# A change to a kernel

A Trainium2 kernel in raw Bass. Each change is traced through the code before it is run; then its result is given, and at the end why.

## The inputs

From the reference program:

~~~python
D_MODEL = 1024
BATCH = 1
SEQ = 512
DEPTH = 2
GRID_W = 64
CTX_LEN = 256
EPS = 1e-6
N_MOD = 6
F32 = jnp.float32
SSD_HEADS = 8
SSD_HEAD_DIM = 64
SSD_INNER = SSD_HEADS * SSD_HEAD_DIM
SSD_GROUPS = 2
SSD_STATE = 64
SSD_CONV_W = 3
SSD_CHUNK = 128
SSD_CONV_DIM = SSD_INNER + 2 * SSD_GROUPS * SSD_STATE
DIFF_HEADS = 4
DIFF_QK_DIM = 32
DIFF_V_DIM = 2 * DIFF_QK_DIM
DIFF_INNER = DIFF_HEADS * DIFF_V_DIM
MLA_HEADS = 4
MLA_Q_LORA = 192
MLA_KV_LORA = 128
MLA_NOPE = 64
MLA_ROPE = 32
MLA_V = 64
MLA_INNER = MLA_HEADS * MLA_V
MIX_WIDTH = SSD_INNER + DIFF_INNER + MLA_INNER
SSD_COLS = 2 * SSD_INNER + 2 * SSD_GROUPS * SSD_STATE + 2 * SSD_HEADS
DIFF_COLS = 3 * DIFF_HEADS * DIFF_V_DIM
MLA_COLS = MLA_Q_LORA + MLA_KV_LORA + MLA_ROPE
IN_COLS = SSD_COLS + DIFF_COLS + MLA_COLS
N_EXPERTS = 16
EC_CAPACITY = 2
EXPERT_FF = 1024
ROPE_BASE = 10000.0
Q_BLOCK = 128
kernel_name = 'hybrid_ssd_diffattn_mla_ecmoe_dit'
~~~

The reference program's inputs, by name, type and shape:

~~~text
x: float32 [1, 512, 1024]
c: float32 [1, 1024]
ctx: float32 [1, 256, 1024]
c_ctx: float32 [1024]
ada_w: float32 [2, 1024, 6144]
ada_b: float32 [2, 6144]
norm_mix_pre: float32 [2, 1024]
norm_mix_post: float32 [2, 1024]
norm_ffn_pre: float32 [2, 1024]
norm_ffn_post: float32 [2, 1024]
w_in: float32 [2, 1024, 2416]
ssd_conv_w: float32 [2, 3, 768]
ssd_conv_b: float32 [2, 768]
ssd_a_log: float32 [2, 2, 8]
ssd_dt_bias: float32 [2, 2, 8]
ssd_d: float32 [2, 8]
ssd_norm: float32 [2, 512]
diff_lam_q1: float32 [2, 32]
diff_lam_k1: float32 [2, 32]
diff_lam_q2: float32 [2, 32]
diff_lam_k2: float32 [2, 32]
diff_subln: float32 [2, 64]
mla_q_norm: float32 [2, 192]
mla_w_q_up: float32 [2, 192, 384]
mla_kv_norm: float32 [2, 128]
mla_w_kv_up: float32 [2, 128, 512]
w_out: float32 [2, 1024, 1024]
router_w: float32 [2, 1024, 16]
router_b: float32 [2, 16]
w_gate: float32 [2, 16, 1024, 1024]
w_up: float32 [2, 16, 1024, 1024]
w_down: float32 [2, 16, 1024, 1024]
~~~

## The kernel

This version passes the check below. Parts that the changes do not touch are left out, as marked.

~~~python
import math
from contextlib import ExitStack
import numpy as np
import concourse.bass as bass
from concourse import mybir
ALU = mybir.AluOpType
ACT = mybir.ActivationFunctionType
F32 = mybir.dt.float32
U32 = mybir.dt.uint32
AX_X = mybir.AxisListType.X
P = 128
D = 1024
KD = D // P
DEPTH = 2
CTX, SEQ, GRID_W = 256, 512, 64
TOK = CTX + SEQ
NT = TOK // P
CT = CTX // P
# ... lines 19 to 22 left out
CONV_T = (SI + 2 * SG * SN) // P
DH, DQ, DV = 4, 32, 64
MH, MQL, MKL, MN, MR, MV = 4, 192, 128, 64, 32, 64
MQK = MN + MR
# ... lines 27 to 32 left out
NE, FF = 16, 1024
CAP_L, CAP_C = 2 * SEQ // NE, 2 * CTX // NE
BLK = 512
# ... lines 36 to 40 left out
K_ID, K_TRU, K_TRL, K_ROT, K_ONE = (i * P for i in range(5))
K_COS = 5 * P
K_SIN = K_COS + SEQ
K_EPS = K_SIN + SEQ
K_MAP = K_EPS + 1
K_TWO = K_MAP + 4
K_SEG = K_TWO + 2
K_GRP = K_SEG + 7
K_ROW = K_GRP + SG
K_END = K_ROW + 3
R_ADAB, R_MPRE, R_FPRE, R_MPOST, R_FPOST = 0, 48, 56, 64, 72
R_CW, R_CB, R_QN, R_KVN, R_SN, R_SUB, R_C = 80, 98, 104, 106, 107, 111, 112
B_ALOG, B_DTB, B_DSK, B_RB, B_LAM, B_END = 0, 16, 32, 40, 56, 184
# ... lines 54 to 82 left out
    for i, base in enumerate((CTX, CTX + SEQ // 2)):
# ... lines 84 to 89 left out
def query_tiles(l):
    return list(range(NT)) if l < DEPTH - 1 else list(range(CT, NT))
def spans(t):
    return ((0, CTX),) if t < CT else ((0, 512), (512, TOK))
def stored(l):
    return sum(len(query_tiles(i)) for i in range(l + 1))
# ... lines 96 to 101 left out
def job_plan():
    at, n = {}, 0
    for l in range(DEPTH):
        q = len(query_tiles(l))
        for name, c in [("par", 1), ("ada0", 4), ("h", NT),
                        ("qk", 4), ("rot", 4), ("v", 2), ("datt", 4 * DH * q),
                        ("mla", 3), ("ada1", 4), ("mlaT", 3), ("mq", MH), ("mrot", MH + 1), ("mk", MH), ("mv", 2),
                        ("matt", 3 * MH * q),
                        ("ada2", 4), ("xbc", CONV_T), ("cum", 1), ("acT", 2), ("z0", 1), ("xT", NT),
                        ("gm", 2), ("rb", 1), ("tail", 3 * q), ("lg", 1), ("aT", 1), ("idx", 1),
                        ("gf", 2)]:
            at[l, name] = n
            n += c
    return at
def att_job(base, maps, n, u, kind, m=0):
    def start(i):
        return base + maps + i * (maps + 1) + max(0, i - 1)
    if kind == "score":
        return base + m if u == 0 else start(u - 1) + m
# ... lines 121 to 126 stand in the diff
        order += [("mix", c + 1)] * (c + 1 < n) + [("out", c)] + [("turn", c - 2)] * (c >= 2)
# ... lines 128 to 157 left out
def expert_turns(b):
# ... lines 159 to 164 stand in the diff
    def tile(self, j):
        return self.ps[j % NSLOT]
    def fill(self, j):
        return self.s_full[j % NSLOT], 1
    def free(self, j):
        return self.s_free[j % NSLOT], 1
    def filled(self, j, turn=0):
        return self.s_full[j % NSLOT], turn + (j // NSLOT + 1)
    def freed(self, j, turn=0):
        return self.s_free[j % NSLOT], turn + (j // NSLOT + 1)
    def empty(self, j, turn=0):
        return (self.s_free[j % NSLOT], turn + j // NSLOT) if j >= NSLOT else self.first
class Tally:
    def __init__(self):
        self.n = {}
    def next(self, sem, k=1):
        self.n[sem.name] = self.n.get(sem.name, 0) + k
        return sem, self.n[sem.name]
# ... lines 183 to 189 stand in the diff
        def sem(name):
            return ctx.enter_context(nc.semaphore(name))
        ring = [sb(f"ring{i}", KD * BLK) for i in range(RING)]
        X = sb("resid", NT * D)
        K = sb("const", K_END)
        wqu = sb("w_q_up", DEPTH * 2 * MH * MQK)
        wkv = sb("w_kv_up", DEPTH * MH * (MN + MV))
        wrt = sb("w_router", DEPTH * KD * NE)
        pack = sb("pack", DEPTH * P)
        par = sb("par", DEPTH * P)
        rowp = sb("rowp", DEPTH * B_END)
        sc = sb("silu_c", KD * 32)
        mrow = [sb(f"mod_rows{i}", BLK) for i in range(2)]
        mraw = sb("mod_raw", 96)
# ... lines 204 to 207 left out
        dummy = sb("mark", 8)
        ssum, rstd = sb("ssum", 64), sb("rstd", 64)
# ... lines 210 to 213 left out
        A = sb("arena", arena_cols)
        ps = [ctx.enter_context(nc.psum_tensor(f"ps{i}", [P, 1024], F32)) for i in range(NSLOT)]
        ring_full = [sem(f"ring_full{i}") for i in range(RING)]
        half_used = sem("half_used")
        s_load, s_x, s_late = sem("first_loads"), sem("residual_loads"), sem("late_loads")
        s_out, s_zero, s_dtw = sem("out_stored"), sem("pack_zeroed"), sem("dt_columns")
        s_xst, x_back = sem("residual_stored"), [sem(f"residual_back{t}") for t in range(NT)]
        J = Slots(ps, [sem(f"ps_full{i}") for i in range(NSLOT)], [sem(f"ps_free{i}") for i in range(NSLOT)],
                  (s_load, 16 * N_FIRST))
        dve_step, act_step = sem("dve_step"), sem("act_step")
        dve_ph, act_ph, pool_ph = sem("dve_phase"), sem("act_phase"), sem("pool_phase")
        S = {n: sem(n) for n in [
            "silu_ready", "mod_rows", "xn_ready", "h_ready", "lam_dots", "lam_exps", "qk_roped", "q_split",
            "negmax", "prob_ready", "o_ss", "o_rstd", "lat_ss", "lat_rstd", "lat_scaled", "kr_ready", "kr_all",
# ... lines 228 to 234 stand in the diff
            "gu_ctx", "gu_lat", "hid_turned", "hid_ctx_turned", "rows_turned", "down_lat", "down_ctx", "blocks_used",
            "silu_ctx", "silu_lat", "hid_ctx", "hid_lat", "hidT_lat", "hidT_ctx", "rows_mod", "y_lat", "y_ctx"]}
        extra_full = [sem(f"extra_full{i}") for i in range(EXTRA)]
        s_fzero, s_hst = sem("sum_rows_zeroed"), sem("rows_stored")
# ... lines 239 to 241 left out
        def kc(c, n=P):
            return K[:, c:c + n]
        ident, ones, eps = kc(K_ID), kc(K_ONE), K[:, K_EPS:K_EPS + 1]
        def Xt(t):
            return X[:, t * D:(t + 1) * D]
# ... lines 247 to 249 left out
        def view(ap, **kw):
            (k, n), = kw.items()
            return ap.rearrange(f"p ({k} n) -> p {k} n", **{k: n})
        def spread(ap, n, axis, shape):
            return ap.unsqueeze(axis).to_broadcast(shape)
        hT = view(ar(0, KD * TOK), k=KD)
# ... lines 256 to 258 left out
        xn = [ar(a1 + i * D, D) for i in range(2)]
        junk = ar(a1 + 2 * D, D)
# ... lines 261 to 268 left out
        QT, KT = view(ar(a1, MH * TOK), h=MH), view(ar(a1 + MH * TOK, MH * TOK), h=MH)
# ... lines 270 to 280 left out
        XC = 640 + SG
        XB = view(xr(0, CONV_T * TOK), m=CONV_T)
# ... lines 283 to 290 left out
        SB, BC = view(ar(a6, 1024), h=SH), ar(a6 + 1024, TOK)
# ... lines 292 to 306 left out
        Fa = view(ar(NT * D, NT * D), t=NT)
# ... lines 308 to 314 left out
        slots, rows, nearer_ = ar(16352, 6 * 48), ar(16640, 3 * NE), ar(16688, NE)
        GBf = [ar(b1 + i * D, D) for i in range(2)]
        diagf = [view(ar(b1 + (2 + i) * D, D), k=KD) for i in range(2)]
        sq_f = ar(b1 + 4 * D, D)
        par_l = [par[:, l * P:(l + 1) * P] for l in range(DEPTH)]
        row_l = [rowp[:, l * B_END:(l + 1) * B_END] for l in range(DEPTH)]
        mod3 = mod[:, :].rearrange("p (m s) -> p m s", s=2)
        cA, cF, cGm, cGf = (coef[:, 16 * i:16 * i + 16].rearrange("p (k s) -> p k s", s=2) for i in range(4))
# ... lines 323 to 326 left out
        sum_hbm = [nc.dram_tensor(f"expert_sums{l}", (TOK, D), F32).ap() for l in range(DEPTH)]
        x_hbm = nc.dram_tensor("residual", (TOK, D), F32).ap()
# ... lines 329 to 340 left out
        zero = A[:, arena_cols - 256:arena_cols]
        row_no, row_gate = small[:, 0:32].bitcast(U32), small[:, 32:64]
        BLOCKS, LET_GO = expert_blocks()
        def expert_block(l, n):
            b, turn = n % XRING, n // XRING + 1
            if b < RING:
                return ring[b], ring_full[b], 16 * (block_base(l) // RING + PRE_BLOCKS // RING + turn)
            return extra[b - RING], extra_full[b - RING], 16 * (l * expert_turns(b) + turn)
# ... lines 349 to 361 stand in the diff
                    return
                if 7 <= b < 15:
                    sp.wait_ge(half_used, l * 12 + b - 2)
# ... lines 365 to 369 left out
                name, k = {4: ("qk", 3), 5: ("v", 1), 6: ("mla", 2), 15: ("xbc", 3),
# ... lines 371 to 410 stand in the diff
                srcs = [aw[:, :, b * BLK:(b + 1) * BLK] for b in range(4)]
                srcs += [wi[:, :, c:c + n] for c, n in ((COL_QK, 512), (COL_V, 256), (COL_MLA, MLA_COLS))]
                srcs += [aw[:, :, b * BLK:(b + 1) * BLK] for b in range(4, 12)]
# ... lines 414 to 440 stand in the diff
                        sp.wait_ge(*let_go(l - 1, [n for n in range(6 * NE) if n % XRING == b][-1]))
                    sp.dma_start(ringv(jl + b)[:, :, 0:src.shape[2]], src).then_inc(ring_full[(jl + b) % RING], 16)
# ... lines 443 to 462 left out
        def _(pool):
# ... lines 464 to 468 left out
            def phase():
                pool.memset(dummy[0:1, 0:1], 0.0).then_inc(pool_ph, 1)
                for s in (pool_ph, dve_ph, act_ph):
                    pool.wait_ge(*g.next(s))
# ... lines 473 to 480 left out
            def add_rows(l, e):
# ... lines 482 to 491 left out
                if ctx_on:
# ... lines 493 to 500 stand in the diff
                    pool.tensor_copy(KT[MN:MQK, h, :], KT[MN:MQK, 0, :]).then_inc(S["kr_all"], 1)
# ... lines 502 to 532 left out
                    src = x_hbm[tiles, :] if l else (T["ctx"][0, tiles, :] if t < CT
                                                     else T["x"][0, (t - CT) * P:(t - CT + 1) * P, :])
# ... lines 535 to 550 left out
                if l + 1 < DEPTH:
                    for i, t in enumerate(q):
# ... lines 553 to 562 stand in the diff
                for s in (act_ph, dve_ph, pool_ph):
                    act.wait_ge(*a.next(s))
            def log_exp_table():
                act.preload_act_table_set("natural_log_exp_and_others")
            def rsqrt(dst, src, n_feat, signal):
                act.activation(dst, src, ACT.Ln, bias=eps, scale=1.0 / n_feat).then_inc(act_step, 1)
                act.wait_ge(*a.next(act_step))
                act.activation(dst, dst, ACT.Exp, scale=-0.5).then_inc(signal, 1)
# ... lines 571 to 573 left out
            def square(t, junk_):
                act.activation(junk_, Xt(t), ACT.Square, accum_out=ssum[:, 56 + t:57 + t]).then_inc(act_step, 1)
                act.wait_ge(*a.next(act_step))
            def latent_norms():
                act.wait_ge(*a.next(S["lat_ss"]))
                act.activation(rstd[:, 0:NT], ssum[:, 0:NT], ACT.Ln, bias=eps, scale=1.0 / MQL)
                act.activation(rstd[:, 8:8 + NT], ssum[:, 8:8 + NT], ACT.Ln, bias=eps, scale=1.0 / MKL).then_inc(act_step, 1)
# ... lines 581 to 606 stand in the diff
                act.wait_ge(*a.next(act_step))
                act.activation(rstd[:, r], rstd[:, r], ACT.Exp, scale=-0.5).then_inc(act_step, 1)
# ... lines 609 to 628 stand in the diff
# ... lines 629 to 648 left out
            for l in range(DEPTH):
                def jb(n):
                    return JOB[l, n]
                rw, pc, q = row_l[l], par_l[l], query_tiles(l)
# ... lines 653 to 671 stand in the diff
# ... lines 672 to 674 left out
                    copy_out(QK[:, m, c:TOK], J.tile(jb("qk") + m)[:, c:TOK], jb("qk") + m, scale=DQ ** -0.5 if m < 2 else 1.0)
                def split_queries(h):
                    for m in range(2):
                        i = 2 * (h % 2) + m
                        act.activation(QS[:, i, tq:TOK], QK[:, h // 2, tq:TOK], ACT.Copy,
                                       scale=K[:, K_MAP + i:K_MAP + i + 1]).then_inc(S["q_split"], 1)
# ... lines 681 to 821 left out
                def normed(i):
                    act.wait_ge(*a.next(S["x_ready"]))
                    square(q[i], rn)
                    residual_rstd(q[i], q[i] + 1)
                    norm_tile(htok[:, q[i], :], q[i])
# ... lines 827 to 882 left out
                for t in q:
# ... lines 884 to 901 stand in the diff
            dve.wait_ge(s_load, 16 * N_FIRST)
            TT = dve.tensor_tensor
            def phase():
# ... lines 905 to 916 stand in the diff
# ... lines 917 to 938 left out
            def parameters(l):
# ... lines 940 to 944 left out
                for i in range(2):
                    dve.tensor_scalar(fac[:, 4 + i:5 + i], pc[:, R_SUB:R_SUB + 1], 1.0 - LINIT[l], None, ALU.mult)
# ... lines 947 to 953 stand in the diff
                dve.wait_ge(*v.next(dve_step))
            def coefficients(l, which):
                for dst, m0, col, one in which:
                    ins = dve.scalar_tensor_tensor(dst, mod3[:, m0:m0 + 8, :], one,
                                                   par_l[l][:, col:col + 8].unsqueeze(2).to_broadcast([P, KD, 2]),
                                                   ALU.add, ALU.mult)
# ... lines 960 to 967 stand in the diff
                rw, pc, q = row_l[l], par_l[l], query_tiles(l)
                nq, t0 = len(q), q[0]
# ... lines 970 to 980 stand in the diff
# ... lines 981 to 1033 left out
                R = slice(MN, MQK)
# ... lines 1035 to 1052 left out
                def mla_finish(u, h, t, j):
                    dve.tensor_scalar(matt[:, t, 256 + h * MV:256 + (h + 1) * MV], J.tile(j)[:, 0:MV],
                                      rcol[:, 2 * (u % 2):2 * (u % 2) + 1], None, ALU.mult).then_inc(*J.free(j))
                attend(l, jb("matt"), 1, MH, mla_weigh, mla_finish)
                phase()
                if l == 0:
                    dve.wait_ge(s_fzero, 16 * NT)
                TT(view(dts[0], t=NT), view(DTV, t=NT),
                   rw[:, B_DTB:B_DTB + 16].unsqueeze(1).to_broadcast([P, NT, 16]), ALU.add).then_inc(dve_step, 1)
                dve.wait_ge(*v.next(dve_step))
                dve.scalar_tensor_tensor(dts[1], dts[0], -1.0, dts[0], ALU.mult, ALU.min).then_inc(S["dt_neg"], 1)
                dve.wait_ge(*v.next(S["dt_exp"]))
                dve.tensor_scalar(dts[2], dts[1], 1.0, None, ALU.add).then_inc(S["dt_w"], 1)
# ... lines 1066 to 1086 left out
                dve.tensor_scalar(dts[1], DTV, 1e-30, None, ALU.max).then_inc(S["dt_floor"], 1)
                dve.wait_ge(*v.next(S["dt_log"]))
                dve.tensor_scalar(dts[1], dts[1], -1.0, None, ALU.mult).then_inc(S["log_ready"], 1)
# ... lines 1090 to 1123 left out
                for t in q:
                    ins = TT(view(Y[:, t, :], h=SH), view(XT[:, t, 0:SI], h=SH),
# ... lines 1126 to 1132 stand in the diff
                def nearer(i):
# ... lines 1134 to 1180 left out
                        dve.tensor_copy(HS[d], ps[3][:, 768:1024]).then_inc(S["rec_out"], 1)
# ... lines 1182 to 1351 left out
                if l + 1 < DEPTH:
                    dve.wait_ge(s_late, 16 * N_LATE)
# ... lines 1354 to 1369 stand in the diff
            pe.wait_ge(s_load, 16 * N_FIRST)
            mm = pe.matmul
            def phase(n):
                for s in (dve_ph, act_ph, pool_ph):
                    pe.wait_ge(*w_.next(s, n))
# ... lines 1375 to 1386 stand in the diff
            def token_major(j, w, tiles, n, stride):
                pe.wait_ge(*J.empty(j))
# ... lines 1389 to 1394 left out
            def turn_tile(j, src, n=KD):
                pe.wait_ge(*J.empty(j))
                o = J.tile(j)
                for k in range(n):
                    ins = pe.transpose(o[:, k * P:(k + 1) * P], src(k), ident)
                ins.then_inc(*J.fill(j))
            def attention(l, heads, base, maps, score, P_of, PT_of, v_of):
# ... lines 1402 to 1424 left out
                for u in range(n):
# ... lines 1426 to 1429 left out
                              n_keys(units[u][1]) // P)
# ... lines 1431 to 1455 stand in the diff
                o = J.tile(j)
                for hf in range(2):
# ... lines 1458 to 1469 stand in the diff
                wb, q = block_base(l), query_tiles(l)
# ... lines 1471 to 1489 stand in the diff
                    pe.wait_ge(*J.empty(j))
# ... lines 1491 to 1534 left out
                R = slice(MN, MQK)
# ... lines 1536 to 1700 left out
                pe.wait_ge(S["rec_out"], r0 + 2 * NT)
# ... lines 1702 to 1708 stand in the diff
                pe.wait_ge(*J.empty(j))
                for k in range(KD):
                    mm(J.tile(j)[0:NE, 0:2], wr[:, k, :], mod3[:, 24 + k, :], start=k == 0, stop=False)
                mm(J.tile(j)[0:NE, 0:2], row_l[l][0:1, B_RB:B_RB + NE], ones[0:1, 0:2], start=False, stop=True)\
# ... lines 1713 to 1882 left out
                phase(1)
# ... lines 1884 to 1890 stand in the diff
          'mla_kv_norm', 'mla_w_kv_up', 'w_out', 'router_w', 'router_b', 'w_gate', 'w_up', 'w_down']
def kernel(**inputs):
# ... lines 1893 to 1895 left out
    arrays, T = {}, {}
# ... lines 1897 to 1900 left out
        T[name] = nc.dram_tensor("in_" + name, arrays["in_" + name].shape, F32, kind="ExternalInput").ap()
# ... lines 1902 to 1905 left out
~~~

## The check

Each version is built for the chip and then run in the instruction-level simulator with its race detector on. The run must end, and the outputs must be finite and agree with the reference within bounds. A version can fail by a data race, a semaphore race, a deadlock, NaN or inf, wrong values, a read of memory that it has not written, or a refusal by the build. The simulator fills memory that was never written with NaN and refuses most reads of bytes that still belong to an earlier tile.

## Change 1, to the kernel above

~~~diff
--- before.py
+++ after.py
@@ -121,6 +121,10 @@
     if kind == "turn":
         return start(u) + (maps if u + 1 < n else 0)
     return base + n * (maps + 2) - 1 if u == n - 1 else att_job(base, maps, n, u + 1, "turn") + 1
+def ada_job(l, part, b):
+    return JOBS[l, f"ada{part}"] + b + (NT if l == 0 and part == 0 and b >= 2 else 0)
+def turn_job(t):
+    return JOBS[0, "h"] - 2 + t
 def tail_job(base, n, kind, i):
     order = [("mix", 0)]
     for c in range(n):
@@ -159,6 +163,7 @@
     return len([n for n in range(6 * NE) if n % XRING == b])
 def block_base(l):
     return l * RING * (PRE_BLOCKS // RING + expert_turns(0))
+JOBS = job_plan()
 class Slots:
     def __init__(self, ps, s_full, s_free, first):
         self.ps, self.s_full, self.s_free, self.first = ps, s_full, s_free, first
@@ -183,7 +188,7 @@
 N_PACK, N_ROWS, N_UPS = 17, 8, 4
 N_FIRST, N_LATE = 1 + N_PACK + N_ROWS, N_UPS + (DEPTH - 1) * (N_PACK + N_ROWS + N_UPS)
 def build(nc, T, out):
-    JOB = job_plan()
+    JOB = JOBS
     with ExitStack() as ctx:
         def sb(name, cols, dt=F32):
             return ctx.enter_context(nc.sbuf_tensor(name, [P, cols], dt))
@@ -228,7 +233,7 @@
             "q_roped", "conv_mid", "xbc_ready", "dt_exp", "dt_w", "dt_ln", "neg_a", "la_ready",
             "dt_neg", "turned_cums", "spread_cums", "decayed",
             "cb_full", "cb_out", "seg_full_f", "seg_full_b", "seg_out_f", "seg_out_b", "z_full", "z_out", "z_ready",
-            "y_full", "y_out", "rec_full", "rec_out", "gated", "dt_floor", "dt_log", "log_ready", "cb_dots", "x_ready", "coef_ready", "ac_ready",
+            "y_full", "y_out", "rec_full", "rec_out", "gated", "dt_floor", "dt_log", "log_ready", "cb_dots", "x_ready", "coef_ready", "x_rstd", "ac_ready",
             "dec_exp", "w_ready", "mask_ready", "xw_ready", "g_rstd", "diag_ready", "m_rstd",
             "router_exp", "aff_ready", "topk_ready", "ft_ready", "routed", "wr_scaled", "top_found", "gates_spread",
             "out_ready",
@@ -349,13 +354,46 @@
         def let_go(l, n):
             name, k = LET_GO[n]
             return S[name], l * LET_GO_COUNT[name] + k
+        def small_loads(load, l, pack_to=None, rows_to=None, ups_to=None):
+            pk = pack[:, l * P:(l + 1) * P]
+            def rows(at, src, n):
+                load(pk[at:at + n, :], src.rearrange("(r c) -> r c", c=P), pack_to)
+            if pack_to is not None:
+                rows(R_C, T["c"][0], KD)
+                rows(R_C + KD, T["c_ctx"], KD)
+                rows(R_ADAB, T["ada_b"][l], 48)
+                for at, nm in ((R_MPRE, "norm_mix_pre"), (R_FPRE, "norm_ffn_pre"), (R_MPOST, "norm_mix_post"),
+                               (R_FPOST, "norm_ffn_post")):
+                    rows(at, T[nm][l], KD)
+                for w in range(3):
+                    rows(R_CW + CONV_T * w, T["ssd_conv_w"][l, w], CONV_T)
+                rows(R_CB, T["ssd_conv_b"][l], CONV_T)
+                rows(R_QN, T["mla_q_norm"][l, 0:P], 1)
+                load(pk[R_QN + 1:R_QN + 2, 0:MQL - P], T["mla_q_norm"][l:l + 1, P:MQL], pack_to)
+                rows(R_KVN, T["mla_kv_norm"][l], 1)
+                rows(R_SN, T["ssd_norm"][l], 4)
+                for i in range(2):
+                    load(pk[R_SUB:R_SUB + 1, i * DV:(i + 1) * DV], T["diff_subln"][l:l + 1, :], pack_to)
+            if rows_to is not None:
+                for at, n, nm in ((B_ALOG, 16, "ssd_a_log"), (B_DTB, 16, "ssd_dt_bias"), (B_DSK, 8, "ssd_d"),
+                                  (B_RB, 16, "router_b"), (B_LAM, 32, "diff_lam_q1"), (B_LAM + 32, 32, "diff_lam_k1"),
+                                  (B_LAM + 64, 32, "diff_lam_q2"), (B_LAM + 96, 32, "diff_lam_k2")):
+                    src = T[nm][l]
+                    if n == 16 and nm != "router_b":
+                        src = src.rearrange("a b -> (a b)")
+                    load(row_l[l][:, at:at + n], src.partition_broadcast(P), rows_to)
+            if ups_to is not None:
+                wq = wqu[:, l * 2 * MH * MQK:(l + 1) * 2 * MH * MQK]
+                load(wq[:, 0:MH * MQK], T["mla_w_q_up"][l, 0:P, :], ups_to)
+                load(wq[0:MQL - P, MH * MQK:2 * MH * MQK], T["mla_w_q_up"][l, P:MQL, :], ups_to)
+                load(wkv[:, l * 512:(l + 1) * 512], T["mla_w_kv_up"][l], ups_to)
+                load(view(wrt[:, l * KD * NE:(l + 1) * KD * NE], k=KD),
+                     T["router_w"][l].rearrange("(k p) n -> p k n", p=P), ups_to)
         block = ctx.enter_context(nc.Block())
         @block.sync
         def _(sp):
-            count = {}
             def load(dst, src, signal):
                 sp.dma_start(dst, src).then_inc(signal, 16)
-                count[signal.name] = count.get(signal.name, 0) + 1
             def block_used(l, b):
                 if b < 4:
                     sp.wait_ge(half_used, l * 12 + b + 1)
@@ -371,40 +409,6 @@
                            16: ("xbc", 5), 18: ("tail", 0), 19: ("tail", 0)}[b]
                 j = tail_job(JOB[l, "tail"], n, "out", n - 1) if b >= 18 else JOB[l, name] + k
                 sp.wait_ge(*J.filled(j))
-            def small_loads(l, rows_to, ups_to):
-                pk = pack[:, l * P:(l + 1) * P]
-                def rows(at, src, n):
-                    load(pk[at:at + n, :], src.rearrange("(r c) -> r c", c=P), rows_to)
-                if rows_to is not None:
-                    rows(R_C, T["c"][0], KD)
-                    rows(R_C + KD, T["c_ctx"], KD)
-                    rows(R_ADAB, T["ada_b"][l], 48)
-                    for at, nm in ((R_MPRE, "norm_mix_pre"), (R_FPRE, "norm_ffn_pre"), (R_MPOST, "norm_mix_post"),
-                                   (R_FPOST, "norm_ffn_post")):
-                        rows(at, T[nm][l], KD)
-                    for w in range(3):
-                        rows(R_CW + CONV_T * w, T["ssd_conv_w"][l, w], CONV_T)
-                    rows(R_CB, T["ssd_conv_b"][l], CONV_T)
-                    rows(R_QN, T["mla_q_norm"][l, 0:P], 1)
-                    load(pk[R_QN + 1:R_QN + 2, 0:MQL - P], T["mla_q_norm"][l:l + 1, P:MQL], rows_to)
-                    rows(R_KVN, T["mla_kv_norm"][l], 1)
-                    rows(R_SN, T["ssd_norm"][l], 4)
-                    for i in range(2):
-                        load(pk[R_SUB:R_SUB + 1, i * DV:(i + 1) * DV], T["diff_subln"][l:l + 1, :], rows_to)
-                    for at, n, nm in ((B_ALOG, 16, "ssd_a_log"), (B_DTB, 16, "ssd_dt_bias"), (B_DSK, 8, "ssd_d"),
-                                      (B_RB, 16, "router_b"), (B_LAM, 32, "diff_lam_q1"), (B_LAM + 32, 32, "diff_lam_k1"),
-                                      (B_LAM + 64, 32, "diff_lam_q2"), (B_LAM + 96, 32, "diff_lam_k2")):
-                        src = T[nm][l]
-                        if n == 16 and nm != "router_b":
-                            src = src.rearrange("a b -> (a b)")
-                        load(row_l[l][:, at:at + n], src.partition_broadcast(P), rows_to)
-                if ups_to is not None:
-                    wq = wqu[:, l * 2 * MH * MQK:(l + 1) * 2 * MH * MQK]
-                    load(wq[:, 0:MH * MQK], T["mla_w_q_up"][l, 0:P, :], ups_to)
-                    load(wq[0:MQL - P, MH * MQK:2 * MH * MQK], T["mla_w_q_up"][l, P:MQL, :], ups_to)
-                    load(wkv[:, l * 512:(l + 1) * 512], T["mla_w_kv_up"][l], ups_to)
-                    load(view(wrt[:, l * KD * NE:(l + 1) * KD * NE], k=KD),
-                         T["router_w"][l].rearrange("(k p) n -> p k n", p=P), ups_to)
             for l in range(DEPTH):
                 jl = block_base(l)
                 aw, wi, wo = (T[n][l].rearrange("(k p) n -> p k n", p=P) for n in ("ada_w", "w_in", "w_out"))
@@ -414,27 +418,12 @@
                 srcs += [wi[:, :, c:c + n] for c, n in ((COL_X, 512), (COL_B, 256), (COL_Z, 512))]
                 srcs += [wo[:, :, b * BLK:(b + 1) * BLK] for b in range(2)]
                 for b, src in enumerate(srcs):
-                    if l == 0:
-                        if b == 0:
-                            load(K[:, :], T["const"], s_load)
-                        if b == 1:
-                            sp.wait_ge(s_zero, 2)
-                            small_loads(0, s_load, None)
-                            assert count[s_load.name] == N_FIRST
-                        if b == 2:
-                            for t in range(NT):
-                                load(Xt(t), T["ctx"][0, t * P:(t + 1) * P, :] if t < CT
-                                     else T["x"][0, (t - CT) * P:(t - CT + 1) * P, :], s_x)
-                        if b == 4:
-                            small_loads(0, None, s_late)
-                            sp.wait_ge(s_zero, 4)
-                            for l1 in range(DEPTH):
-                                for t in query_tiles(l1):
-                                    sp.dma_start(sum_hbm[l1][t * P:(t + 1) * P, :].rearrange("p (a n) -> p a n", n=256),
-                                                 zero.unsqueeze(1).to_broadcast([P, 4, 256])).then_inc(s_fzero, 16)
-                            for l1 in range(1, DEPTH):
-                                small_loads(l1, s_late, s_late)
-                            assert count[s_late.name] == N_LATE
+                    if l == 0 and b == 0:
+                        load(K[:, :], T["const"], s_load)
+                        for t in range(NT):
+                            load(Xt(t), T["ctx"][0, t * P:(t + 1) * P, :] if t < CT
+                                 else T["x"][0, (t - CT) * P:(t - CT + 1) * P, :], s_x)
+                        small_loads(load, 0, rows_to=s_load)
                     if b >= RING:
                         block_used(l, b - RING)
                     elif l:
@@ -493,8 +482,19 @@
                     pool.wait_ge(S["y_ctx"], l * NE + e + 1)
                     pool.indirect_dma_start(quarters_sum[l], at_rows(e, NE), y_c[e % 2], None, compute_op=ALU.add)\
                         .then_inc(put_ctx, 16)
+            def load(dst, src, signal):
+                pool.dma_start(dst, src).then_inc(signal, 16)
             for l in range(DEPTH):
                 phase()
+                if l == 0:
+                    small_loads(load, 0, ups_to=s_late)
+                    for l1 in range(1, DEPTH):
+                        small_loads(load, l1, s_late, s_late, s_late)
+                    pool.wait_ge(s_zero, 4)
+                    for l1 in range(DEPTH):
+                        for t in query_tiles(l1):
+                            pool.dma_start(sum_hbm[l1][t * P:(t + 1) * P, :].rearrange("p (a n) -> p a n", n=256),
+                                           zero.unsqueeze(1).to_broadcast([P, 4, 256])).then_inc(s_fzero, 16)
                 phase()
                 pool.wait_ge(*g.next(S["kr_ready"]))
                 for h in range(1, MH):
@@ -553,10 +553,11 @@
                         if t in query_tiles(l + 1):
                             pool.wait_ge(S["x_ready"], nq + i + 1)
                             pool.dma_start(x_hbm[t * P:(t + 1) * P, :], Xt(t)).then_inc(s_xst, 16)
-                phase()
         @block.scalar
         def _(act):
             a = Tally()
+            act.wait_ge(s_zero, 2)
+            small_loads(lambda dst, src, signal: act.dma_start(dst, src).then_inc(signal, 16), 0, pack_to=s_load)
             act.wait_ge(s_load, 16 * N_FIRST)
             def phase():
                 act.activation(dummy[0:1, 1:2], K[0:1, 0:1], ACT.Copy).then_inc(act_ph, 1)
@@ -581,26 +582,23 @@
                 act.wait_ge(*a.next(act_step))
                 act.activation(rstd[:, 0:NT], rstd[:, 0:NT], ACT.Exp, scale=-0.5)
                 act.activation(rstd[:, 8:8 + NT], rstd[:, 8:8 + NT], ACT.Exp, scale=-0.5).then_inc(S["lat_rstd"], 1)
+            def rows_out(l, part, b):
+                act.wait_ge(half_used, l * 12 + 4 * part + b + 1)
+                if 4 * part + b >= 2:
+                    act.wait_ge(*J.filled(ada_job(l, part, b - 2) if b >= 2 else ada_job(l, part - 1, b + 2)))
+                act.activation(mrow[b % 2][:, :], J.tile(ada_job(l, part, b))[:, 0:BLK], ACT.Copy).then_inc(S["mod_rows"], 1)
+            def columns_out(l, part, b):
+                j, c = ada_job(l, part, b), 8 * (4 * part + b)
+                act.wait_ge(*J.filled(j))
+                act.activation(mraw[:, c:c + 8], J.tile(j)[:, BLK:BLK + 8], ACT.Copy).then_inc(*J.free(j))
             def modulation(l, part):
                 for b in range(5):
-                    j = JOB[l, f"ada{part}"] + b
-                    if l == 0 and part == 0 and b == 2:
-                        act.wait_ge(s_x, 16 * NT)
-                        for t in range(NT):
-                            square(t, junk)
                     if part == 1 and b == 1:
                         latent_norms()
                     if b < 4:
-                        n = l * 12 + 4 * part + b + 1
-                        act.wait_ge(half_used, n)
-                        if 4 * part + b >= 2:
-                            before = JOB[l, f"ada{part}"] + b - 2 if b >= 2 else JOB[l, f"ada{part - 1}"] + b + 2
-                            act.wait_ge(*J.filled(before))
-                        act.activation(mrow[b % 2][:, :], J.tile(j)[:, 0:BLK], ACT.Copy).then_inc(S["mod_rows"], 1)
+                        rows_out(l, part, b)
                     if b >= 1:
-                        act.wait_ge(*J.filled(j - 1))
-                        c = 8 * (4 * part + b - 1)
-                        act.activation(mraw[:, c:c + 8], J.tile(j - 1)[:, BLK:BLK + 8], ACT.Copy).then_inc(*J.free(j - 1))
+                        columns_out(l, part, b - 1)
             def residual_rstd(t0, t1):
                 r = slice(56 + t0, 56 + t1)
                 act.activation(rstd[:, r], ssum[:, r], ACT.Ln, bias=eps, scale=1.0 / D).then_inc(act_step, 1)
@@ -609,20 +607,38 @@
                 act.wait_ge(*a.next(act_step))
             def norm_tile(dst, t):
                 act.activation(dst, Xt(t), ACT.Copy, scale=rstd[:, 56 + t:57 + t]).then_inc(S["xn_ready"], 1)
-            def modulate(dst, j, c_scale, c_shift, s):
-                act.wait_ge(*J.filled(j))
-                for k in range(KD):
-                    ins = act.activation(dst[:, k, :], J.tile(j)[:, k * P:(k + 1) * P], ACT.Identity,
-                                         bias=c_shift[:, k, s:s + 1], scale=c_scale[:, k, s:s + 1])
-                ins.then_inc(*J.free(j))
-            def conditioning(l):
-                act.wait_ge(*J.freed(JOB[l, "par"]))
+            def modulate(dst, src, k, s):
+                return act.activation(dst, src, ACT.Identity, bias=mod3[:, k, s:s + 1], scale=cA[:, k, s:s + 1])
+            def first_rows():
+                act.wait_ge(*J.freed(JOB[0, "par"]))
                 act.wait_ge(s_zero, 1)
                 act.activation(view(sc[:, :], k=KD)[:, :, 0:2],
-                               par_l[l][:, R_C:R_C + 16].rearrange("p (s k) -> p k s", s=2), ACT.Silu)\
+                               par_l[0][:, R_C:R_C + 16].rearrange("p (s k) -> p k s", s=2), ACT.Silu)\
                     .then_inc(S["silu_ready"], 1)
                 log_exp_table()
-                modulation(l, 0)
+                act.wait_ge(s_x, 16 * NT)
+                for t in range(NT):
+                    square(t, sq_f)
+                residual_rstd(0, NT)
+                rows_out(0, 0, 0)
+                norm_tile(Fa[:, 0, :], 0)
+                rows_out(0, 0, 1)
+                columns_out(0, 0, 0)
+                norm_tile(Fa[:, 1, :], 1)
+                columns_out(0, 0, 1)
+                for t in range(2, NT):
+                    norm_tile(Fa[:, t, :], t)
+                rows_out(0, 0, 2)
+                rows_out(0, 0, 3)
+                columns_out(0, 0, 2)
+                columns_out(0, 0, 3)
+                for t in range(NT):
+                    act.wait_ge(*J.freed(turn_job(t)))
+                act.wait_ge(S["coef_ready"], 1)
+                for k in range(KD // 2, KD):
+                    for s, c0, c1 in ((1, 0, CTX), (0, CTX, TOK)):
+                        ins = modulate(hT[:, k, c0:c1], hT[:, k, c0:c1], k, s)
+                ins.then_inc(S["h_ready"], 1)
             def softmax(l, heads, base, maps, P_of, PT_of, after_exps=None):
                 units = [(h, t) for h in range(heads) for t in query_tiles(l)]
                 n = len(units)
@@ -653,19 +669,19 @@
                 nq = len(q)
                 ctx_on = l < DEPTH - 1
                 if l == 0:
-                    conditioning(0)
-                def h_tile(t):
-                    if l == 0 and t == 1:
-                        act.wait_ge(S["coef_ready"], 1)
-                    modulate(hT[:, :, t * P:(t + 1) * P], jb("h") + t, cA, mod3[:, 0:8, :], 1 if t < CT else 0)
-                residual_rstd(0, NT)
-                for t in range(NT):
-                    if t >= 2:
-                        act.wait_ge(*J.filled(jb("h") + t - 2))
-                    norm_tile(xn[t % 2], t)
-                    if t % 2 == 0 and t:
-                        h_tile(t - 1)
-                h_tile(NT - 1)
+                    first_rows()
+                else:
+                    act.wait_ge(S["coef_ready"], l + 1)
+                    for b in (0, 2, 4):
+                        j = jb("h") + b
+                        act.wait_ge(*J.filled(j))
+                        for i in range(4 if b == 0 else 2):
+                            if b == 0:
+                                ins = modulate(hT[:, i, 0:CTX], J.tile(j)[:, i * CTX:(i + 1) * CTX], i, 1)
+                            else:
+                                ins = modulate(hT[:, 2 * b - 4 + i, CTX:TOK], J.tile(j)[:, i * SEQ:(i + 1) * SEQ],
+                                               2 * b - 4 + i, 0)
+                        ins.then_inc(*J.free(j))
                 phase()
                 act.wait_ge(*a.next(S["lam_dots"]))
                 act.activation(lam[:, 132:134], lam[:, 128:130], ACT.Exp).then_inc(S["lam_exps"], 1)
@@ -884,18 +900,26 @@
                     act.dma_start(Fa[:, t, :], sum_hbm[l][t * P:(t + 1) * P, :]).then_inc(sum_loaded[t], 16)
                 for s in range(2):
                     copy_out(GBf[s], J.tile(jb("gf") + s)[:, :], jb("gf") + s)
-                if ctx_on:
-                    conditioning(l + 1)
-                for t in q:
+                def summed(t):
                     act.wait_ge(sum_loaded[t], 16 * (l + 1 if t >= CT else 1))
                     act.activation(sq_f, Fa[:, t, :], ACT.Square, accum_out=ssum[:, t:t + 1]).then_inc(act_step, 1)
                     act.wait_ge(*a.next(act_step))
-                rsqrt(rstd[:, q[0]:NT], ssum[:, q[0]:NT], D, S["m_rstd"])
+                    rsqrt(rstd[:, t:t + 1], ssum[:, t:t + 1], D, S["m_rstd"])
+                def residual(t):
+                    act.wait_ge(*a.next(S["x_ready"]))
+                    square(t, sq_f)
+                    rsqrt(rstd[:, 56 + t:57 + t], ssum[:, 56 + t:57 + t], D, S["x_rstd"])
+                for i, t in enumerate(q):
+                    summed(t)
+                    if ctx_on:
+                        if i < 4:
+                            rows_out(l + 1, 0, i)
+                        if 1 <= i <= 4:
+                            columns_out(l + 1, 0, i - 1)
+                        if i:
+                            residual(q[i - 1])
                 if ctx_on:
-                    for t in q:
-                        act.wait_ge(*a.next(S["x_ready"]))
-                        square(t, sq_f)
-                phase()
+                    residual(q[-1])
         @block.vector
         def _(dve):
             v = Tally()
@@ -905,12 +929,8 @@
                 dve.memset(dummy[0:1, 4:5], 0.0).then_inc(dve_ph, 1)
                 for s in (dve_ph, act_ph, pool_ph):
                     dve.wait_ge(*v.next(s))
-            def modulate(dst, j, c_scale, c_shift, s):
-                dve.wait_ge(*J.filled(j))
-                TT(dst, view(J.tile(j)[:, :], k=KD), c_scale[:, :, s].unsqueeze(2).to_broadcast([P, KD, P]),
-                   ALU.mult).then_inc(*J.free(j))
-                dve.wait_ge(*J.freed(j))
-                return TT(dst, dst, c_shift[:, :, s].unsqueeze(2).to_broadcast([P, KD, P]), ALU.add)
+            def modulate(dst, src, k, s):
+                return dve.tensor_scalar(dst, src, cA[:, k, s:s + 1], mod3[:, k, s:s + 1], ALU.mult, ALU.add)
             def attend(l, base, maps, heads, weigh, finish):
                 units = [(h, t) for h in range(heads) for t in query_tiles(l)]
                 n = len(units)
@@ -947,7 +967,7 @@
                 dve.memset(fac[:, 6:8], 1.0)
             def add_bias(l, part, b0, b1):
                 for b in range(4):
-                    dve.wait_ge(*J.freed(JOB[l, part] + b))
+                    dve.wait_ge(*J.freed(ada_job(l, part, b)))
                 TT(mod3[:, 4 * b0:4 * b1, :], mraw[:, 8 * b0:8 * b1].rearrange("p (m s) -> p m s", s=2),
                    par_l[l][:, R_ADAB + 4 * b0:R_ADAB + 4 * b1].unsqueeze(2).to_broadcast([P, 4 * (b1 - b0), 2]),
                    ALU.add).then_inc(dve_step, 1)
@@ -960,8 +980,9 @@
                 ins.then_inc(dve_step, 1)
                 dve.wait_ge(*v.next(dve_step))
             def first_modulation(l):
-                add_bias(l, "ada0", 0, 4)
+                add_bias(l, 0, 0, 4)
                 coefficients(l, ((cA, 8, R_MPRE, 1.0),))
+                dve.memset(dummy[0:1, 5:6], 0.0).then_inc(S["coef_ready"], 1)
             for l in range(DEPTH):
                 def jb(n):
                     return JOB[l, n]
@@ -970,11 +991,17 @@
                 ctx_on = l < DEPTH - 1
                 if l == 0:
                     parameters(0)
+                    for t in range(NT):
+                        dve.wait_ge(*J.filled(turn_job(t)))
+                        dve.tensor_copy(hT[:, :, t * P:(t + 1) * P], view(J.tile(turn_job(t))[:, :], k=KD))\
+                            .then_inc(*J.free(turn_job(t)))
                     first_modulation(0)
-                    dve.memset(dummy[0:1, 5:6], 0.0).then_inc(S["coef_ready"], 1)
-                for t in range(0, NT, 2):
-                    modulate(hT[:, :, t * P:(t + 1) * P], jb("h") + t, cA, mod3[:, 0:8, :],
-                             1 if t < CT else 0).then_inc(S["h_ready"], 1)
+                    for t in range(NT):
+                        dve.wait_ge(*J.freed(turn_job(t)))
+                    for k in range(KD // 2):
+                        for s, c0, c1 in ((1, 0, CTX), (0, CTX, TOK)):
+                            ins = modulate(hT[:, k, c0:c1], hT[:, k, c0:c1], k, s)
+                    ins.then_inc(S["h_ready"], 1)
                 phase()
                 for i in range(2):
                     c = B_LAM + 64 * i
@@ -1126,7 +1153,7 @@
                              db[:, t, :].unsqueeze(2).to_broadcast([P, SH, SP]), ALU.mult)
                 ins.then_inc(dve_step, 1)
                 dve.wait_ge(*v.next(dve_step))
-                add_bias(l, "ada2", 4, 12)
+                add_bias(l, 2, 4, 12)
                 coefficients(l, ((cGm, 16, R_MPOST, 0.0), (cF, 32, R_FPRE, 1.0), (cGf, 40, R_FPOST, 0.0)))
                 c0, r0 = stored(l) - nq, 2 * NT * l
                 gates = gate_order(q)
@@ -1354,16 +1381,34 @@
                     parameters(l + 1)
                 for s in range(2):
                     dve.wait_ge(*J.freed(jb("gf") + s))
-                dve.wait_ge(*v.next(S["m_rstd"]))
-                for t in q:
+                def normed(t):
+                    dve.wait_ge(*v.next(S["x_rstd"]))
+                    dve.tensor_scalar(Fa[:, t, :], Xt(t), rstd[:, 56 + t:57 + t], None, ALU.mult).then_inc(S["xn_ready"], 1)
+                def turned_out(b):
+                    j = JOB[l + 1, "h"] + b
+                    dve.wait_ge(*J.filled(j))
+                    for i in range(4 if b == 1 else 2):
+                        if b == 1:
+                            ins = modulate(hT[:, 4 + i, 0:CTX], J.tile(j)[:, i * CTX:(i + 1) * CTX], 4 + i, 1)
+                        else:
+                            ins = modulate(hT[:, 2 * b - 4 + i, CTX:TOK], J.tile(j)[:, i * SEQ:(i + 1) * SEQ], 2 * b - 4 + i, 0)
+                    ins.then_inc(*J.free(j))
+                for i, t in enumerate(q):
+                    dve.wait_ge(*v.next(S["m_rstd"]))
                     dve.scalar_tensor_tensor(Fa[:, t, :], Fa[:, t, :], rstd[:, t:t + 1], GBf[1 if t < CT else 0],
                                              ALU.mult, ALU.mult).then_inc(dve_step, 1)
                     dve.wait_ge(*v.next(dve_step))
                     TT(Xt(t), Xt(t), Fa[:, t, :], ALU.add).then_inc(S["x_ready"] if l + 1 < DEPTH else S["out_ready"], 1)
+                    if l + 1 < DEPTH:
+                        dve.wait_ge(*v.next(S["x_ready"]))
+                        if i:
+                            normed(q[i - 1])
                 if l + 1 < DEPTH:
-                    dve.wait_ge(*v.next(S["x_ready"], nq))
                     first_modulation(l + 1)
-                phase()
+                    turned_out(1)
+                    normed(q[-1])
+                    turned_out(3)
+                    turned_out(5)
         @block.tensor
         def _(pe):
             w_ = Tally()
@@ -1375,12 +1420,10 @@
             def arrived(j, turn=0):
                 pe.wait_ge(ring_full[j % RING], turn + (j // RING + 1) * 16)
                 return ringv(j)
-            def feature_major(j, w, col, n, t0=0, late=None):
+            def feature_major(j, w, col, n, t0=0):
                 pe.wait_ge(*J.empty(j))
                 o = J.tile(j)
                 for c0, c1 in ((t0 * P, 512), (512, TOK)):
-                    if late and c0 == 512:
-                        late()
                     for k in range(KD):
                         ins = mm(o[0:n, c0:c1], w[:, k, col:col + n], hT[:, k, c0:c1], start=k == 0, stop=k == KD - 1)
                 ins.then_inc(*J.fill(j))
@@ -1431,25 +1474,29 @@
                     if u:
                         values(u - 1)
                 values(n - 1)
+            def block_rows(l, part, blk, b):
+                sc3 = view(sc[:, :], k=KD)
+                j = ada_job(l, part, b)
+                pe.wait_ge(*J.empty(j))
+                o = J.tile(j)
+                w = arrived(blk + b)
+                for k in range(KD):
+                    r = 32 * (k % 4)
+                    ins = mm(o[r:r + 32, 0:BLK], sc3[:, k, :], w[:, k, :], start=k < 4, stop=k >= 4)
+                ins.then_inc(half_used, 1)
+            def block_columns(l, part, b):
+                j = ada_job(l, part, b)
+                pe.wait_ge(*w_.next(S["mod_rows"]))
+                for c in range(4):
+                    ins = mm(J.tile(j)[:, BLK + 2 * c:BLK + 2 * c + 2], mrow[b % 2][:, c * P:(c + 1) * P],
+                             kc(K_TWO, 2), start=True, stop=True)
+                ins.then_inc(*J.fill(j))
             def modulation(l, part, blk):
-                sc3 = view(sc[:, :], k=KD)
                 for b in range(5):
-                    j = JOB[l, f"ada{part}"] + b
                     if b < 4:
-                        pe.wait_ge(*J.empty(j))
-                        o = J.tile(j)
-                        w = arrived(blk + b)
-                        for k in range(KD):
-                            r = 32 * (k % 4)
-                            ins = mm(o[r:r + 32, 0:BLK], sc3[:, k, :], w[:, k, :], start=k < 4, stop=k >= 4)
-                        ins.then_inc(half_used, 1)
+                        block_rows(l, part, blk, b)
                     if b >= 1:
-                        pe.wait_ge(*w_.next(S["mod_rows"]))
-                        o = J.tile(j - 1)
-                        for c in range(4):
-                            ins = mm(o[:, BLK + 2 * c:BLK + 2 * c + 2], mrow[(b - 1) % 2][:, c * P:(c + 1) * P],
-                                     kc(K_TWO, 2), start=True, stop=True)
-                        ins.then_inc(*J.fill(j - 1))
+                        block_columns(l, part, b - 1)
             def gate_rows(j, dg):
                 pe.wait_ge(*w_.next(S["diag_ready"]))
                 pe.wait_ge(*J.empty(j))
@@ -1458,12 +1505,37 @@
                     ins = mm(o[:, hf * 512:(hf + 1) * 512], ones, dg[:, 4 * hf:4 * hf + 4, :].rearrange("p k n -> p (k n)"),
                              start=True, stop=True)
                 ins.then_inc(*J.fill(j))
-            def conditioning(l):
+            def parameters_turned(l):
                 j = JOB[l, "par"]
                 pe.wait_ge(*J.empty(j))
                 pe.transpose(J.tile(j)[:, 0:P], pack[:, l * P:(l + 1) * P], ident).then_inc(*J.fill(j))
+            def first_rows():
+                parameters_turned(0)
                 pe.wait_ge(*w_.next(S["silu_ready"]))
-                modulation(l, 0, block_base(l))
+                block_rows(0, 0, 0, 0)
+                block_rows(0, 0, 0, 1)
+                block_columns(0, 0, 0)
+                block_columns(0, 0, 1)
+                for t in range(NT):
+                    pe.wait_ge(*w_.next(S["xn_ready"]))
+                    turn_tile(turn_job(t), lambda k: Fa[:, t, k * P:(k + 1) * P])
+                block_rows(0, 0, 0, 2)
+                block_rows(0, 0, 0, 3)
+                block_columns(0, 0, 2)
+                block_columns(0, 0, 3)
+                pe.wait_ge(*w_.next(S["h_ready"], 2))
+            def normed_rows_turned(base):
+                for t in range(NT):
+                    pe.wait_ge(*w_.next(S["xn_ready"]))
+                    for k in range(KD):
+                        b, at = (k // 4, (k % 4) * CTX + t * P) if t < CT else (2 + k // 2, (k % 2) * SEQ + (t - CT) * P)
+                        if t in (0, CT) and k % (4 if t < CT else 2) == 0:
+                            pe.wait_ge(*J.empty(base + b))
+                        ins = pe.transpose(J.tile(base + b)[:, at:at + P], Fa[:, t, k * P:(k + 1) * P], ident)
+                        if t in (CT - 1, NT - 1) and k % (4 if t < CT else 2) == (3 if t < CT else 1):
+                            ins.then_inc(*J.fill(base + b))
+                for b in range(6):
+                    pe.wait_ge(*J.freed(base + b))
             for l in range(DEPTH):
                 def jb(n):
                     return JOB[l, n]
@@ -1471,19 +1543,12 @@
                 nq, t0 = len(q), q[0]
                 ctx_on = l < DEPTH - 1
                 if l == 0:
-                    conditioning(0)
-                for t in range(NT):
-                    pe.wait_ge(*w_.next(S["xn_ready"]))
-                    turn_tile(jb("h") + t, lambda k: xn[t % 2][:, k * P:(k + 1) * P])
-                pe.wait_ge(*w_.next(S["h_ready"], 2))
-                pe.wait_ge(*J.freed(jb("h") + 1))
-                pe.wait_ge(*J.freed(jb("h") + 3))
-                def last_tiles():
-                    pe.wait_ge(*w_.next(S["h_ready"]))
-                    pe.wait_ge(*J.freed(jb("h") + 5))
+                    first_rows()
+                else:
+                    normed_rows_turned(jb("h"))
                 w = arrived(wb + 4)
                 for m in range(4):
-                    feature_major(jb("qk") + m, w, m * P, P, t0 if m < 2 else 0, last_tiles if m == 0 else None)
+                    feature_major(jb("qk") + m, w, m * P, P, t0 if m < 2 else 0)
                 for m in range(4):
                     j = jb("rot") + m
                     pe.wait_ge(*J.freed(jb("qk") + m))
@@ -1702,7 +1767,7 @@
                 pe.wait_ge(S["z_out"], z0 + nq - 1)
                 for s in range(2):
                     gate_rows(jb("gm") + s, diag[s])
-                phase(4 if l == 0 else 5)
+                phase(4)
                 wo = [arrived(wb + 18), arrived(wb + 19)]
                 wr = view(wrt[:, l * KD * NE:(l + 1) * KD * NE], k=KD)
                 j = jb("rb")
@@ -1884,7 +1949,8 @@
                 for s in range(2):
                     gate_rows(jb("gf") + s, diagf[s])
                 if ctx_on:
-                    conditioning(l + 1)
+                    parameters_turned(l + 1)
+                    modulation(l + 1, 0, block_base(l + 1))
 _NAMES = ['x', 'c', 'ctx', 'c_ctx', 'ada_w', 'ada_b', 'norm_mix_pre', 'norm_mix_post', 'norm_ffn_pre',
           'norm_ffn_post', 'w_in', 'ssd_conv_w', 'ssd_conv_b', 'ssd_a_log', 'ssd_dt_bias', 'ssd_d', 'ssd_norm',
           'diff_lam_q1', 'diff_lam_k1', 'diff_lam_q2', 'diff_lam_k2', 'diff_subln', 'mla_q_norm', 'mla_w_q_up',
~~~

### Trace

1. The hunks in order, without judgement.
 - `ada_job`, `turn_job`: renumber slot jobs in layer 0. `JOBS` goes global. Semaphore `x_rstd` is added.
 - `small_loads`: becomes shared. SP keeps const, X and row loads; ACT loads `pack` of layer 0; Pool takes ups, layer 1 loads and the zero-fill of `sum_hbm`.
 - The end-of-layer `phase()` goes from Pool, ACT and DVE; PE takes `phase(4)` in both layers.
 - ACT: `rows_out`, `columns_out`, `first_rows`, per-tile `summed` and `residual`; `modulate` works on one k.
 - DVE: copies turned tiles into `hT`, modulates k 0..3 in place, and has `normed` and `turned_out` at the layer end.
 - PE: `block_rows`, `block_columns`, `first_rows`, `normed_rows_turned`. `late` goes from `feature_major`.

2. Job numbers. In layer 0, `par`=0, `ada0`=1, `h`=5 and `qk`=11. `ada_job` gives 1, 2, then 1+2+6=9 and 10; `turn_job(t)` gives 3..8. So 0..10 are each used once, and PE fills them in that order: par, rows 0 and 1, turns 3..8, rows 2 and 3. The PSUM tiles are 1024 fp32 columns, two 2 KiB banks, and PSUM has eight banks (the Trainium skill's PSUM page), so NSLOT is at most 4; 4 is taken. Job 4 needs job 0 freed (DVE `parameters`), job 5 needs job 1 (ACT `columns_out(0,0,0)`), job 6 needs job 2, jobs 7 and 8 need 3 and 4 (DVE copies), and jobs 9 and 10 need 5 and 6. All are freed without needing later jobs.

3. Does layer 0 deadlock? ACT: silu, squares, rows 0 (half_used 1), normalise tile 0, rows 1 (half_used 2), columns 0, tile 1, columns 1, tiles 2..5, rows 2. PE: rows 0, rows 1, columns 0 (mod_rows 1), columns 1 (mod_rows 2), six turns (xn_ready 1..6), rows 2, rows 3, columns 2, columns 3. `rows_out(0,0,2)` waits for half_used 3, which PE gives after the turns; those need only tiles ACT has already issued. `rows_out(0,0,3)` waits for half_used 4, before PE's `block_columns(0,0,2)`. `mrow[0]` is rewritten at b=2 only after `filled(ada_job 0)`. No cycle.

4. `hT` in layer 0. DVE copies all tiles with `.then_inc(*J.free(turn_job(t)))`. Both ACT and DVE wait for `J.freed(turn_job(t))` for all t before changing `hT` in place; ACT takes k 4..7, DVE 0..3, so they are disjoint. ACT also waits for `coef_ready` 1, which follows the `dve_step` wait in `coefficients`. PE waits for `h_ready` by 2, one from each engine. The increment rides each engine's last instruction, and the Trainium skill's TensorE page calls both queues strict FIFO.

5. First loads. `N_FIRST` = 1+17+8 = 26. SP issues 1 const and 8 rows; ACT issues pack: 2+1+4+3+1+1+1+1+1+2 = 17. The sum is 26 and waits ask for the whole 416, so three sources on one semaphore are harmless. ACT waits for `s_zero` 2 before the pack loads, as SP did. X loads stay on `s_x`, waited for in full.

6. Late loads. Pool issues 4 + 29 = 33 = `N_LATE`. Layer 1's `pack` half is loaded before `pool.wait_ge(s_zero, 4)`. Is its zeroing ordered? Pool's `phase()` comes first and waits for `act_ph`, which ACT raises after its own `s_zero` 2 wait. That closes it at the strength SP had. `row_l` is loaded whole, and the ups as far as they are read.

7. Zero-fill. `zero` is the arena's last 256 columns; its reads now come after the first phase. Could an earlier write spoil it? The new early writers are `Fa` (columns 6144..12287) and `sq_f` at `b1 + 4 * D`. `b1` and `arena_cols` are in lines left out, so the overlap of `sq_f` with `zero` cannot be settled; no printed line shows one. Writes between the phase and DVE's `s_fzero` wait were unordered against the old zero-fill too, so the move itself adds no new pair there. DVE's `s_fzero` wait remains, with the ten DMAs again on one queue.

8. Layer-end loop. ACT, i=0: `summed(0)` (m_rstd), rows 0. i=1: summed, rows 1, columns 0, `residual(0)`. i=4: columns 3, `residual(3)`. i=5: `residual(4)`, then `residual(5)`. DVE, i: m_rstd, `Fa` scaled, `Xt` added, x_ready, then `normed(i-1)`, which needs x_rstd from ACT's iteration i. That iteration needs x_ready i-1 and PE's rows, neither needing DVE's `normed(i-1)`. PE's rows need `par` freed, and `parameters(l + 1)` stands before the loop. No cycle. Six x_ready waits on each side keep the tallies. `sc` is not recomputed, but `R_C` holds the same `c` and `c_ctx` in every layer.

9. Hazards in `Fa`. `normed(t)` overwrites `Fa[t]` after DVE's x_ready wait, so the `TT` that read it is complete; ACT's square of `Fa[t]` precedes m_rstd. ACT's statistic reaches DVE through x_rstd, on the final `Exp`.

10. `normed_rows_turned`. Context fills tiles 0 and 1 with 4 k × 256 = 1024 columns; latent tiles 2..5 take 2 k × 512. At t=2, k=4 PE wants tile base+4 empty, so base+0 freed. ACT frees it after `coef_ready` 2 and its fill at t=1, k=3. `first_modulation(l + 1)` raises that after the loop without needing PE past modulation. base+5 wants base+1, freed by `turned_out(1)`, which precedes `normed(q[-1])` and needs tiles 0 and 1 only. The last tile's xn_ready then fills 2..5, freed by ACT 2, 4 and DVE 3, 5. The cycle suspected at `turned_out(1)` before `normed(5)` is absent.

11. Bytes and operands. `hT[:, i, 0:256]` reads `i*CTX`, matching `(k % 4) * CTX + t * P`; latent indices `2*b-4+i` match `2 + k // 2`. ACT and DVE read different tiles, hence different banks. The two DVE scalars are fp32 `[P,1]`, legal. Several transposes per bank do not accumulate. PE waits for all six `freed` before reading `hT`.

12. Removed phases. Each of ACT, DVE and Pool drops one per layer, and PE's layer 1 goes from 5 to 4, so the tallies agree. Without that barrier, `hT` is written over expert buffers; writers wait for PE fills after all expert matmuls, and DVE for m_rstd, which follows the sum loads. The waits ordering those loads behind Pool's scatters are in lines left out. Pool's store of `Xt` was only issued before the old phase; its completion wait is `s_xst`, unprinted, and that phase never supplied it.

13. Weighing. No fault follows from the printed lines. The riskiest new access is DVE and ACT writing `hT` with no barrier at the layer's end; `dve.wait_ge(*J.filled(j))` and PE's `J.freed(base + b)` close it. The position of `sq_f` against `zero` stays open. The forecast is a pass.

Verdict before the run: it passes the check (chance of passing: 73 in 100).

### Result

The version failed with a semaphore race.

~~~text
SemaphoreRace: DVE (I-3732) waits for semaphore $218 sum_rows_zeroed >= 96, which can be met by Pool (I-580) (incremented it to 16), Pool (I-581) (incremented it to 32), Pool (I-582) (incremented it to 48), Pool (I-583) (incremented it to 64), Pool (I-584) (incremented it to 80), Pool (I-585) (incremented it to 96) and also by Pool (I-584) (incremented it to 80), Pool (I-585) (incremented it to 96), Pool (I-586) (incremented it to 112), Pool (I-587) (incremented it to 128), Pool (I-588) (incremented it to 144), Pool (I-589) (incremented it to 160): on hardware the wait may pass after either.
~~~

## Trying a fix

DVE I-3732 is `dve.wait_ge(s_fzero, 16 * NT)`, 16*6 = 96. Pool I-580 to I-585 are layer 0's six fills of `sum_hbm`; I-586 to I-589 are layer 1's four, on the same semaphore, up to 160. Nothing printed orders the four after the six, so I-584 to I-589 also make six increments of 16 and pass 96 while layer 0's rows may be unwritten. The change set it off by moving the fills from `sp.dma_start` to `pool.dma_start`; step 7 took "again on one queue" for enough. Layer 1's increments must follow layer 0's full count. A Pool wait for `16 * stored(l1)` after each layer (96, then 160) supplies that for every waiter, and puts all ten reads of `zero` before Pool's next `phase()`. Raising only DVE's count would leave any left-out wait for 96 exposed. `s_load`, `s_x` and the printed `s_late` waits ask full counts.

~~~diff
--- before.py
+++ after.py
@@ -496,4 +496,5 @@
                             pool.dma_start(sum_hbm[l1][t * P:(t + 1) * P, :].rearrange("p (a n) -> p a n", n=256),
                                            zero.unsqueeze(1).to_broadcast([P, 4, 256])).then_inc(s_fzero, 16)
+                        pool.wait_ge(s_fzero, 16 * stored(l1))
                 phase()
                 pool.wait_ge(*g.next(S["kr_ready"]))
~~~

Layer 1's fills are issued only after 96 has arrived, so DVE's 96 can come from layer 0 alone. The fills need nothing from another engine after `s_zero` 4, so the waits on Pool add no cycle, and no count changes. What remains is what the race may have hidden: `sq_f` against `zero`, a left-out `s_late` wait, and the rewritten layer end. A pass is more likely than not. Chance of passing: 73 in 100.

The patched version passed the check.

The run confirms that the added waits end the race and that no second fault showed; the patched version was not run on a chip. The patch cures the fault but orders more than it needs. "Layer 1's increments must follow layer 0's full count" is too strong: a DVE wait for 160 would also do. Pool's second `phase()` now holds ACT and DVE at their second `phase()` until all ten fills have landed. The "left-out wait for 96" was a guess.

## Why change 1 failed

A DMA's increment of the same size that a `>=` wait did not count, and that the waiter does not already know to have landed, is safe only when it is ordered after the wait or after the increments counted. The Trainium skill's DMA page has each engine post its own +1, so one queue gives no such order. Before the change, SP's later ring loads, which PE awaits, likely protected the partial wait. On a chip the early pass is a real hazard; how often delay hides it is not run.

The trace in hindsight. Step 7 went wrong. It closed on "DVE's `s_fzero` wait remains, with the ten DMAs again on one queue" and never set the count that the wait asks for against the total in flight. Step 5 had used the right test on `s_load`, a wait for the whole total, and step 7 did not apply it.

The same step also said that writes before DVE's `s_fzero` wait "were unordered against the old zero-fill too", so that the move adds no new pair there. It did not show this: the old fills stood ahead of later SP ring loads that PE awaits, and the new ones on Pool have no such follower in the printed lines. That was visible in the removed `if b == 4:` block and the ring `sp.dma_start` after it. The patched version puts a wait on Pool where that follower was missing.

To carry over. When DMAs that share a semaphore move to another queue, compare each wait on it with the total of increments in flight, and look for later awaited DMAs on the old queue that had been ordering a partial wait.
